# A change to a kernel

A Trainium2 kernel in raw Bass. Each change is traced through the code before it is run; then its result is given, and at the end why.

## The inputs

From the reference program:

~~~python
D_MODEL = 1024
BATCH = 1
SEQ = 256
DEPTH = 1
DEC_BATCH = 1
DEC_SEQ = 1024
PAST_LEN = 128
HEAD_DIM = 64
MIX_WIDTH = D_MODEL
ATTN_WIDTH = MIX_WIDTH // 2
GMLP_WIDTH = MIX_WIDTH - ATTN_WIDTH
N_ATTN_HEADS = ATTN_WIDTH // HEAD_DIM
N_GMLP_GROUPS = GMLP_WIDTH // HEAD_DIM
IN_PROJ_WIDTH = 3 * ATTN_WIDTH + 2 * GMLP_WIDTH
GMLP_CHUNK = 128
DILATED_BRANCHES = ((128, 1), (512, 4), (2048, 16))
ATTN_BLOCK = 64
N_REL_BUCKETS = 32
REL_MAX_DISTANCE = 1024
N_EXPERTS = 16
EC_CAPACITY_FACTOR = 2
D_FF_EXPERT = 2816
DEEPNORM_ALPHA = (2 * DEPTH) ** 0.25
DEEPNORM_BETA = (8 * DEPTH) ** -0.25
LN_EPS = 1e-5
kernel_name = 'hybrid_dilated_attn_gmlp_ec_moe_encoder'
_drawn_inputs = setup_inputs
def setup_inputs(seed: int = 0) -> dict:
    key = jax.random.key(seed)
    ks = jax.random.split(key, 20)
    f32 = jnp.float32
    nrm = lambda k, shape, s: jax.random.normal(k, shape, f32) * s
    return {
        'x_prompt': nrm(ks[0], (BATCH, SEQ, D_MODEL), 1.0),
        'x_sample': nrm(ks[1], (DEC_BATCH, DEC_SEQ, D_MODEL), 1.0),
        'rel_bias_table': nrm(ks[2], (N_REL_BUCKETS, N_ATTN_HEADS), 0.5),
        'w_in': nrm(ks[3], (DEPTH, D_MODEL, IN_PROJ_WIDTH), D_MODEL ** -0.5),
        'b_in': nrm(ks[4], (DEPTH, IN_PROJ_WIDTH), 0.02),
        'gmlp_ln_g': 1.0 + nrm(ks[5], (DEPTH, GMLP_WIDTH), 0.02),
        'gmlp_ln_b': nrm(ks[6], (DEPTH, GMLP_WIDTH), 0.02),
        'gmlp_w_s': nrm(ks[7], (DEPTH, N_GMLP_GROUPS, GMLP_CHUNK, GMLP_CHUNK), GMLP_CHUNK ** -0.5),
        'gmlp_b_s': 1.0 + nrm(ks[8], (DEPTH, N_GMLP_GROUPS, GMLP_CHUNK), 0.02),
        'w_out': nrm(ks[9], (DEPTH, MIX_WIDTH, D_MODEL), MIX_WIDTH ** -0.5 * DEEPNORM_BETA),
        'ln1_g': 1.0 + nrm(ks[10], (DEPTH, D_MODEL), 0.02),
        'ln1_b': nrm(ks[11], (DEPTH, D_MODEL), 0.02),
        'w_router': nrm(ks[12], (DEPTH, D_MODEL, N_EXPERTS), D_MODEL ** -0.5),
        'w_gate': nrm(ks[13], (DEPTH, N_EXPERTS, D_MODEL, D_FF_EXPERT), D_MODEL ** -0.5),
        'w_up': nrm(ks[14], (DEPTH, N_EXPERTS, D_MODEL, D_FF_EXPERT), D_MODEL ** -0.5),
        'w_down': nrm(ks[15], (DEPTH, N_EXPERTS, D_FF_EXPERT, D_MODEL), D_FF_EXPERT ** -0.5 * DEEPNORM_BETA),
        'ln2_g': 1.0 + nrm(ks[16], (DEPTH, D_MODEL), 0.02),
        'ln2_b': nrm(ks[17], (DEPTH, D_MODEL), 0.02),
    }
def setup_inputs(seed=0):
    import zlib
    import numpy as np
    out = dict(_drawn_inputs(seed))
    spreads = {}
    factors = {'b_in': 4.726,
     'gmlp_ln_g': 28.297,
     'gmlp_ln_b': 29.089,
     'gmlp_b_s': 32.613,
     'ln1_b': 2.676,
     'ln2_g': 8.137,
     'ln2_b': 8.21,
     'rel_bias_table': 5.874,
     'ln1_g': 2.688}
    for name, (base, spread) in spreads.items():
        noise = np.random.default_rng([zlib.crc32(name.encode()), seed]).standard_normal(out[name].shape)
        drawn = base * np.exp(spread * noise) if base else spread * noise
        out[name] = __import__('jax').numpy.asarray(drawn.astype(out[name].dtype))
    for name, factor in factors.items():
        out[name] = (out[name] * factor).astype(out[name].dtype)
    return out
~~~

## The kernel

This version passes the check below. Parts that the changes do not touch are left out, as marked.

~~~python
import math
from contextlib import ExitStack
import numpy as np
import concourse.bass as bass
from concourse import mybir
F32 = mybir.dt.float32
F32R = mybir.dt.float32r
U32 = mybir.dt.uint32
ALU = mybir.AluOpType
ACT = mybir.ActivationFunctionType
AX_X = mybir.AxisListType.X
P = 128
D = 1024
KT = D // P
L_PROMPT, L_SAMPLE = 256, 1024
TOKENS = L_PROMPT + L_SAMPLE
TILES = TOKENS // P
PT = L_PROMPT // P
HEADS, HD = 8, 64
AW = HEADS * HD
E_IN = 5 * AW
EXPERTS, FF = 16, 2816
FT = FF // P
CAP_P, CAP_S = 2 * L_PROMPT // EXPERTS, 2 * L_SAMPLE // EXPERTS
# ... lines 25 to 27 left out
N_BUCKETS, MAX_DIST = 32, 1024
REL = 2 * L_SAMPLE
# ... lines 30 to 32 left out
CHUNKS = [(c, min(CHUNK, FF - c)) for c in range(0, FF, CHUNK)]
NC = len(CHUNKS)
# ... lines 35 to 40 left out
QUARTER = 256
# ... lines 42 to 58 left out
def relative_rows():
# ... lines 60 to 67 left out
    rows = np.zeros((N_BUCKETS + 1, REL), np.float32)
    rows[bucket, np.arange(REL)] = 1.0
    rows[N_BUCKETS] = np.where(count > 0, np.log(np.maximum(count, 1)), MASKED)
    return rows
def build(nc, a, outs):
# ... lines 73 to 80 left out
    with ExitStack() as ctx:
        def sem(name):
            return ctx.enter_context(nc.semaphore(name))
        psum = ctx.enter_context(nc.psum_tensor("banks", [P, 8, 512], F32))
        HI, LO = 0, 1
        def place(name, start, *shape, dt=F32):
            with ExitStack() as alone:
                if start:
                    alone.enter_context(nc.sbuf_tensor(name + "_below", [P, start], F32))
                return alone.enter_context(nc.sbuf_tensor(name, [P, *shape], dt))[(slice(None),) * (1 + len(shape))]
# ... lines 91 to 110 left out
        def q_tile(et):
            return qT_first[:, et, :] if et < 3 else qT_last[:, 0, :]
        relT = [place(f"relT{i}", at, BIAS_W) for i, at in enumerate((30720, 4352))]
        scored = place("scored", 6272, 2, L_SAMPLE)
        probs = [place(f"probs{i}", at, L_SAMPLE) for i, at in enumerate((8320, 9344, 10368, 11392))]
        probsT = [place(f"probsT{i}", at, KT, P) for i, at in enumerate((12416, 13440, 14464, 15488))]
        q_parts = [place(f"q_parts{i}", at, TOKENS, dt=F32R) for i, at in enumerate((0, 16512))]
# ... lines 118 to 123 stand in the diff
        ln1_g, ln1_b = ln1[:, 0, :], ln1[:, 1, :]
        wr = place("w_router", 27648, KT, 32)
        lpart = place("logit_parts", 27904, P)
        addup = place("sum_of_four", 28032, EXPERTS)
        x_again = place("x_again", 16384, 2, D)
        wout_front = place("wout_parts_front", 0, 8, D, dt=F32R)
        wout_back = place("wout_parts_back", 37888, 8, D, dt=F32R)
        catT = place("catT_parts", 28672, 2, 2, KT, P, dt=F32R)
# ... lines 132 to 134 left out
        x1T = place("x1T", 14336, 2, KT, P)
        aff_a = place("aff_rows", 18432, L_SAMPLE // 2)
        aff_b = place("aff_rows_next", 16384, L_SAMPLE // 2)
# ... lines 138 to 171 left out
        ident = place("ident", 52480, P)
# ... lines 173 to 182 left out
        den = place("den", 52784, 8)
        rden = place("rden", 52800, 4)
# ... lines 185 to 191 left out
        s_job = sem("job_done")
        s_free = {"act": sem("freed_by_act"), "dve": sem("freed_by_dve")}
        s_rel_out, s_relT = sem("rel_stored"), [sem(f"relT_in{i}") for i in range(2)]
        s_gelu = sem("gelu_done")
        s_stat, s_rstd, s_vn = sem("stats_done"), sem("rstd_ready"), sem("vn_ready")
        s_pool = sem("pool_chain")
# ... lines 198 to 205 stand in the diff
        s_kq, s_rest = sem("qk_high"), sem("qk_rest")
        s_dup = [[sem(f"parts_in{i}{j}") for j in range(2)] for i in range(2)]
        s_zero = sem("zero_rows")
        s_catTc, s_mix = sem("catT_copied"), sem("mix_done")
        s_res = sem("resid_done")
        s_x1, s_ax1, s_x1st = sem("x1_ready"), sem("ax1_ready"), [sem(f"x1_stored{i}") for i in range(2)]
# ... lines 212 to 238 left out
        CH = [(0, 512), (512, 512), (1024, 256)]
# ... lines 240 to 255 left out
        for n, (_, _, eng) in enumerate(jobs):
            freed.append(1 + sum(e == eng for _, _, e in jobs[:n]))
# ... lines 258 to 262 left out
        PAIRS = L_SAMPLE // P // 2
        ROUNDS = HEADS * PAIRS
        PER_HEAD = 2 * PAIRS + 1
        SHORT_ROUND = 1
        S_TILE = PT
        def tile_no(R, i):
            h, r = divmod(R, PAIRS)
# ... lines 270 to 282 stand in the diff
                pair_uses += [("scores", tile_no(R, 0)), ("scores", tile_no(R, 1))]
            if short_scored_in(R - 2):
                pair_uses += [("turned", short_no((R - 2) // PAIRS))]
            if 1 <= R <= ROUNDS:
                pair_uses += [("turned", tile_no(R - 1, 0)), ("turned", tile_no(R - 1, 1))]
        bank_pair = {use: 2 * (n % 3) for n, use in enumerate(pair_uses)}
        used_before = {use: pair_uses[n - 3] for n, use in enumerate(pair_uses) if n >= 3}
        value_groups = []
        for R in range(ROUNDS):
            if R == ROUNDS - 2:
                value_groups.append((short_no(HEADS - 1),))
            value_groups.append((tile_no(R, 0), tile_no(R, 1)))
            if short_scored_in(R - 1) and R < ROUNDS - 2:
                value_groups.append((short_no((R - 1) // PAIRS),))
        group_of = {n: g for g, tiles in enumerate(value_groups) for n in tiles}
        taken_out = [2 * g for g in range(len(value_groups))]
        def value_bank(R):
            return 7 if R == ROUNDS - 1 else 6
        PIECES = [(0, L_PROMPT), (L_PROMPT, L_SAMPLE)]
        OF_PIECE = [slice(L_SAMPLE, TOKENS), slice(0, L_SAMPLE)]
        def parts_col(token):
            return (token - L_PROMPT) % TOKENS
# ... lines 305 to 312 left out
        HIGH_STEPS = [(what, piece) for piece in (1, 0) for what in ("k", "q")]
        HIGH_AT = {0: (0,), 1: (1,), 2: (2, 3)}
        REST_STEPS = [(what, c) for what in ("k", "q") for c in range(L_PROMPT, TOKENS, L_PROMPT)] + \
# ... lines 316 to 336 left out
        def unit_src(e, u):
            if u < GU_UNITS:
                c, ks, kind = chunk_of(u)
                c0, n = CHUNKS[c]
# ... lines 341 to 347 left out
        def _(sp):
# ... lines 349 to 358 left out
            sp.dma_start(gln_g, a["gmlp_ln_g"][0:1, :].to_broadcast([P, AW])).then_inc(s_const, 16)
            sp.dma_start(gln_b, a["gmlp_ln_b"][0:1, :].to_broadcast([P, AW])).then_inc(s_const, 16)
# ... lines 361 to 363 left out
            sp.dma_start(v_bias, a["b_in"][0:1, 2 * AW:3 * AW].to_broadcast([P, AW])).then_inc(s_const, 16)
# ... lines 365 to 368 left out
            for i in range(2):
                for e in range(AW // P):
                    sp.dma_start(bsT[HD * i:HD * i + HD, e, :],
                                 a["gmlp_b_s"][0, 2 * e + i:2 * e + i + 1, :].to_broadcast([HD, P])).then_inc(s_bs, 16)
            load_win(2)
            sp.wait_ge(s_free["dve"], freed[rel_jobs[-1]])
            sp.dma_start(rel_d[:, :], rel_bias[0:HEADS, :]).then_inc(s_rel_out, 16)
            for n in range(3, len(WUNITS)):
                load_win(n)
            def load_relT(h):
                if h >= 2:
                    sp.wait_ge(s_scored, PER_HEAD * (h - 1))
# ... lines 381 to 387 left out
            for i, name in enumerate(("ln1_g", "ln1_b")):
                sp.dma_start(ln1[:, i, :], a[name][0:1, :].to_broadcast([P, D])).then_inc(s_ln1, 16)
# ... lines 390 to 395 left out
            def copy_parts(h, piece):
# ... lines 397 to 400 left out
                sp.dma_start(k_high[slot][there, cols].bitcast(F32), k_high[slot][here, cols].bitcast(F32)).then_inc(done, 16)
                if piece == 1:
                    sp.wait_ge(s_kq, len(HIGH_STEPS) * (h - 1) + HIGH_STEPS.index(("q", piece)) + 1)
                    sp.dma_start(by_tiles(q_again[slot][there, :].bitcast(F32)),
                                 by_tiles(q_parts[slot][here, cols].bitcast(F32))[:, again_tiles(h), :]).then_inc(done, 16)
                sp.wait_ge(s_rest, len(REST_STEPS) * (h - 1) + REST_OF_PIECE[piece]["k"])
                for half in (here, there)[0:1 + piece]:
                    sp.dma_start(k_low[slot][half, cols].bitcast(F32), kT[here, h // 2, tokens]).then_inc(done, 16)
                sp.wait_ge(s_rest, len(REST_STEPS) * (h - 1) + REST_OF_PIECE[piece]["q"])
                sp.dma_start(q_parts[slot][there, cols].bitcast(F32), q_tile(h // 2)[here, tokens]).then_inc(done, 16)
# ... lines 411 to 421 left out
            for piece in range(2):
                sp.wait_ge(s_dup[1][piece], PARTS_IN[piece] * (HEADS // 2))
            sp.dma_start(wout[:, 6:8, :], w_rows[:, 6:8, :]).then_inc(s_wout, 16)
            sp.dma_start(wout[:, 0:4, :], w_rows[:, 0:4, :]).then_inc(s_wout, 16)
            sp.wait_ge(s_pv, len(value_groups))
            load_x(0)
            load_x(1)
            for t in range(TILES):
# ... lines 430 to 432 left out
                rows = slice(tile_at(t) * P, (tile_at(t) + 1) * P)
                sp.dma_start(x1_d[rows, :], x1[:, t % 2]).then_inc(s_x1st[t % 2], 16)
                sp.wait_ge(s_ax1, t + 1)
                sp.dma_start(acc_d[rows, :], ax1[:, t % 2]).then_inc(s_x1st[t % 2], 16)
# ... lines 437 to 448 left out
            for i, name in enumerate(("ln2_g", "ln2_b")):
                sp.dma_start(ln2[:, i, :], a[name][0:1, :].to_broadcast([P, D])).then_inc(s_ln2, 16)
# ... lines 451 to 456 left out
        def _(pe):
# ... lines 458 to 460 left out
            def job(name):
                n = jn[0]
                assert jobs[n][0] == name
                if n >= 8:
                    eng, c = jobs[n - 8][2], freed[n - 8]
                    if c > waited[eng]:
                        pe.wait_ge(s_free[eng], c)
                        waited[eng] = c
# ... lines 469 to 474 left out
            def turn_x(t):
                pe.wait_ge(s_x[t], 16)
                for i in range(2):
                    bank, _ = job("xT")
# ... lines 479 to 481 left out
            def rows_unit(name, w, t):
                bank, _ = job(name)
# ... lines 484 to 497 left out
            for i in range(4):
                bank, _ = job("rel")
# ... lines 500 to 502 left out
            for i in range(2):
                bank, _ = job("ws")
# ... lines 505 to 507 left out
            for u, (name, half, _) in enumerate(WUNITS):
                if u == 0:
                    continue
                if (name, half) == ("v", 0):
                    pe.wait_ge(s_free["act"], freed[rel_jobs[-1] + 2])
                    for t in range(TILES):
                        bank, _ = job("gm")
# ... lines 515 to 521 left out
                if name in ("q", "k", "gu"):
                    for _ in range(6):
                        bank, (et, c) = job(name)
                        j, (c0, cn) = et % 2, CH[c]
                        for k in range(KT):
                            last = three_parts(bank[:, 0:cn], lambda p: w[:, p, k, j * P:(j + 1) * P],
                                               lambda p: x_parts[:, p, k, c0:c0 + cn], k == 0, k == KT - 1)
                        last.then_inc(s_job, 1)
                else:
                    for t in range(TILES):
                        rows_unit(name, w, t)
            freed_in_all = {eng: sum(e == eng for _, _, e in jobs) for eng in ("act", "dve")}
            pe.wait_ge(s_free["act"], freed_in_all["act"] - 2)
            pe.wait_ge(s_free["dve"], freed_in_all["dve"])
# ... lines 536 to 542 stand in the diff
                    pe.wait_ge(s_sh[piece], 3 + piece)
                    pe.wait_ge(s_sl[piece], 2 + piece)
                else:
                    pe.wait_ge(s_dup[h % 2][piece], PARTS_IN[piece] * ((h + 1) // 2))
            def scores(R):
                h, r = divmod(R, PAIRS)
                if r == 0:
                    parts_ready(h, 1)
                first = [0, 0]
                for i in range(2):
                    first[i] = pair_free(("scores", tile_no(R, i)))
                    q0 = (2 * r + i) * P
# ... lines 555 to 572 stand in the diff
                        q = q_parts[h % 2][half, tile * P:(tile + 1) * P] if i == h % 2 else q_again[h % 2][half, r * P:(r + 1) * P]
# ... lines 574 to 589 stand in the diff
                else:
                    pe.wait_ge(s_scored, short_no(HEADS - 1) + 1)
                for k in range(KT):
                    for i in range(2):
                        last = nc.tensor.matmul(psum[HD * i:HD * i + HD, bank, 0:P], v_rows[:, S_TILE + k, h * HD:(h + 1) * HD],
                                                probsT[tiles[i] % 4][:, k, :], start=k == 0, stop=k == KT - 1)
# ... lines 596 to 602 stand in the diff
                    for j in range(PT):
                        last = nc.tensor.matmul(psum[HD * j:HD * j + HD, 6, P:2 * P], v_rows[:, k, h * HD:(h + 1) * HD],
# ... lines 605 to 610 stand in the diff
                if R >= 2:
                    values(R - 2)
                if short_scored_in(R - 3):
                    short_values((R - 3) // PAIRS)
                if short_scored_in(R - 2):
                    turn_probs(short_no((R - 2) // PAIRS), PT * PT)
# ... lines 617 to 626 stand in the diff
                    pe.wait_ge(s_catTc, t + 1)
                    if t >= 2:
                        pe.wait_ge(s_res, t - 1)
                for n, k in enumerate(W_ORDER):
                    if t == 0 and j == 0:
                        pe.wait_ge(s_ol, n + 1)
                    if j == 0 and n == 2 and t >= 2:
                        logits(t - 2)
                    if j == 1 and n == KT // 2 and t >= 1:
                        x1_transposes(t - 1)
                    last = three_parts(psum[:, 2 + 2 * (t % 2) + j, :], lambda p: catT[:, p, t % 2, k, :],
                                       lambda p: w_out_part(p, k)[:, j * 512:(j + 1) * 512], n == 0, n == KT - 1)
                if j == 1:
                    last.then_inc(s_mix, 1)
            def x1_transposes(t):
                pe.wait_ge(s_x1, t + 1)
                if t == 0:
                    pe.wait_ge(s_att, 2 * len(value_groups))
# ... lines 645 to 662 left out
            def aff_transpose(t):
# ... lines 664 to 666 left out
                nc.tensor.transpose(psum[:, 1, 0:P], aff[:, t % 2, :], ident).then_inc(s_affT, 1)
# ... lines 668 to 683 left out
            nc.tensor.transpose(psum[:, 1, 0:80], top_idf[0:80, :], ident[0:80, 0:80]).then_inc(s_topT, 1)
# ... lines 685 to 687 left out
            nc.tensor.transpose(psum[:, 2, 0:80], id4[0:80, :], ident[0:80, 0:80]).then_inc(s_topT, 1)
# ... lines 689 to 740 left out
            def hidden_transposes(e, c):
# ... lines 742 to 747 left out
                nc.tensor.transpose(psum[0:n // 4, up_bank, 0:P], hid_p[:, c % 2, 0:n // 4], ident).then_inc(s_hT, 1)
# ... lines 749 to 796 left out
        def _(act):
            act.dma_start(rowb, a["b_in"][0:1, 4 * AW:5 * AW].to_broadcast([P, AW])).then_inc(s_rowb, 16)
            act.dma_start(table[0:N_BUCKETS, :], a["rel_bias_table"]).then_inc(s_rel_in, 16)
            def split_win(u):
# ... lines 801 to 803 left out
                nc.scalar.copy(win_parts[:, HI, u % 2], win_raw[:, u % 2]).then_inc(s_wh, 1)
            def first_high(piece):
                (c0, cn), (here, there) = PIECES[piece], halves(0)
                tokens, cols = slice(c0, c0 + cn), OF_PIECE[piece]
                nc.scalar.copy(k_high[0][here, cols], kT[here, 0, tokens]).then_inc(s_sh[piece], 1)
                nc.scalar.copy(q_parts[0][here, cols], q_tile(0)[here, tokens]).then_inc(s_sh[piece], 1)
                nc.scalar.copy(k_high[0][there, cols], kT[here, 0, tokens]).then_inc(s_sh[piece], 1)
# ... lines 811 to 815 left out
            for n, (name, arg, eng) in enumerate(jobs):
# ... lines 817 to 836 left out
                bank = psum[:, n % 8, :]
                if name == "gu":
                    et, c = arg
                    c0, cn = CH[c]
# ... lines 841 to 843 left out
                    nc.scalar.activation(gmT[:, et, c0:c0 + cn], bank[:, 0:cn], ACT.Gelu_apprx_tanh, bias=b_u[:, et:et + 1],
                                         scale=1.0).then_inc(s_free["act"], 1)
                elif name == "ws":
                    nc.scalar.copy(wsT[:, arg], bank.rearrange("p (g q) -> p g q", q=P)).then_inc(s_free["act"], 1)
                else:
                    et, c = arg
                    c0, cn = CH[c]
                    if name == "k" and arg == (0, 0):
                        nc.scalar.mul(b_qk[:, 0:4], b_qk[:, 0:4], -(HD ** -0.5)).then_inc(s_bq, 1)
# ... lines 853 to 856 left out
                    nc.scalar.activation(dst, bank[:, 0:cn], ACT.Identity, bias=b,
                                         scale=-(HD ** -0.5) if name == "q" else 1.0).then_inc(s_free["act"], 1)
# ... lines 859 to 861 left out
            def split_high(h, step):
                what, piece = HIGH_STEPS[step]
                c0, cn = PIECES[piece]
                here = halves(h)[0]
                if h >= 2 and step == 0:
                    act.wait_ge(s_qk, (PAIRS + 1) * (h - 1))
                src = (q_tile(h // 2) if what == "q" else kT[:, h // 2, :])[here, c0:c0 + cn]
                nc.scalar.copy((q_parts if what == "q" else k_high)[h % 2][here, OF_PIECE[piece]], src).then_inc(s_kq, 1)
            def probs_copy(n, blocks):
                act.wait_ge(s_pt, n + 1)
                if n >= 4:
                    act.wait_ge(s_pv, group_of[n - 4] + 1)
                b = bank_pair["turned", n]
                src = psum[:, b:b + 2, :].rearrange("p b (k c) -> p (b k) c", c=P)[:, 0:blocks, :]
                nc.scalar.copy(probsT[n % 4][:, 0:blocks, :], src).then_inc(s_ptc, 1)
            def exponent(n):
# ... lines 878 to 896 stand in the diff
                tokens = slice(tile_at(t) * P, (tile_at(t) + 1) * P)
                nc.scalar.copy(catT[:, HI, t % 2, 4:8], gmT[:, :, tokens])
                nc.scalar.copy(catT[:, HI, t % 2, 0:4], attT[:, :, tokens]).then_inc(s_ch, 1)
            def wout_high(k):
                nc.scalar.copy(w_out_part(HI, k), wout[:, k, :]).then_inc(s_oh, 1)
            act.wait_ge(s_free["act"], sum(e == "act" for _, _, e in jobs))
            act.wait_ge(s_job, len(jobs))
            first_high(0)
            for R in range(ROUNDS + 1):
# ... lines 906 to 911 stand in the diff
                    probs_copy(short_no((R - 2) // PAIRS), PT * PT)
                if R == ROUNDS - 1:
# ... lines 914 to 920 stand in the diff
                    short_exponents(R // PAIRS)
                if R // PAIRS + 1 < HEADS:
                    for step in HIGH_AT.get(R % PAIRS, ()):
                        split_high(R // PAIRS + 1, step)
                if R == ROUNDS - PAIRS:
                    act.wait_ge(s_wout_gm, 16)
                    act.wait_ge(s_qk, (PAIRS + 1) * (HEADS - 1))
# ... lines 928 to 933 stand in the diff
                if k == 2:
                    act.wait_ge(s_pv, len(value_groups))
                if k == 3:
                    act.wait_ge(s_ol, W_ORDER.index(1) + 1)
                wout_high(k)
            act.wait_ge(s_att, 2 * len(value_groups))
            for t in range(TILES + 2):
                if t >= 2:
# ... lines 942 to 945 left out
                    nc.scalar.copy(lpart, psum[:, 1, 0:P]).then_inc(s_lpc, 1)
# ... lines 947 to 949 left out
                    nc.scalar.activation(aff_e[:, m % 2], psum[:, 1, 0:EXPERTS], ACT.Exp, bias=smx[:, m % 2:m % 2 + 1], scale=1.0,
                                         accum_out=ssum[:, m % 2:m % 2 + 1]).then_inc(s_sexp, 1)
                if t + 1 < TILES:
                    cat_copy(t + 1)
                if 1 <= t <= TILES:
# ... lines 955 to 962 left out
                    nc.scalar.copy(x1T[:, m % 2], psum[:, 6:8, :].rearrange("p b (k c) -> p (b k) c", c=P)).then_inc(s_x1Tc, 1)
            def xs_copy(e):
                banks = xs_banks(e)
                for b in range(2):
                    act.wait_ge(s_xsT, 2 * e + b + 1)
                    nc.scalar.copy(xs_parts[:, HI, 4 * b:4 * b + 4, :], psum[:, banks[b], :].rearrange("p (k c) -> p k c", k=4)).then_inc(s_xsH, 1)
# ... lines 969 to 985 left out
            def hidden_high(e, c):
# ... lines 987 to 989 left out
                nc.scalar.copy(h_parts[:, HI, f0:f0 + nf, :], psum[:, gate_bank, 0:nf * P].rearrange("p (f s) -> p f s", s=P)).then_inc(s_hh, 1)
# ... lines 991 to 993 left out
                else:
                    quarters = psum[0:64, up_bank, 0:P].rearrange("p (f i s) -> p f i s", i=2, s=CAP_P)
                    nc.scalar.copy(h_short[0:64, f0:f0 + 2, :], quarters[:, :, 0, :])
                    nc.scalar.copy(h_short[64:P, f0:f0 + 2, :], quarters[:, :, 1, :]).then_inc(s_hp, 1)
# ... lines 998 to 1003 left out
            def ys_short(e):
                act.wait_ge(s_raw, e * NB + NB)
                nc.scalar.activation(ys_p, psum[:, short_bank(e, NC), 0:QUARTER], ACT.Copy, scale=gates[:, 1, e:e + 1]).then_inc(s_ys, 1)
            def normalise(i):
                act.wait_ge(s_frs, i + 1)
                nc.scalar.activation(fin[i % FIN_RING], fin[i % FIN_RING], ACT.Identity,
                                     bias=nmr[:, i:i + 1], scale=rstd[:, i:i + 1]).then_inc(s_norm, 1)
# ... lines 1011 to 1016 left out
            def unit_high(n):
# ... lines 1018 to 1020 left out
                nc.scalar.copy(w_parts[:, HI, n % SPLIT, :], raw[:, n % RING, :]).then_inc(s_hi, 1)
# ... lines 1022 to 1048 left out
        def _(dve):
            chain = [0]
            def link(ins):
                chain[0] += 1
                ins.then_inc(s_dch, 1)
                dve.wait_ge(s_dch, chain[0])
# ... lines 1055 to 1061 left out
            def gmlp_norm(t):
                dve.wait_ge(s_rstd, t + 1)
                link(nc.vector.scalar_tensor_tensor(vn[:, t, :], vn[:, t, :], mv[:, t, 0:1], gln_g, ALU.subtract, ALU.mult))
                nc.vector.scalar_tensor_tensor(vn[:, t, :], vn[:, t, :], rstd[:, t:t + 1], gln_b, ALU.mult, ALU.add).then_inc(s_vn, 1)
# ... lines 1066 to 1072 left out
            for n, (name, arg, eng) in enumerate(jobs):
# ... lines 1074 to 1079 left out
                bank = psum[:, n % 8, :]
                done = lambda ins: ins.then_inc(s_free["dve"], 1)
# ... lines 1082 to 1123 left out
            def first_low(piece):
# ... lines 1125 to 1127 left out
                low(k_low[0][here, cols], kT[here, 0, tokens], k_high[0][here, cols]).then_inc(s_sl[piece], 1)
                dve.wait_ge(s_sh[piece], 2)
                low(q_parts[0][there, cols], q_tile(0)[here, tokens], q_parts[0][here, cols]).then_inc(s_sl[piece], 1)
                if piece == 1:
                    low(k_low[0][there, cols], kT[here, 0, tokens], k_high[0][here, cols]).then_inc(s_sl[piece], 1)
            def biased(h, qt, src, n, cols, col):
                hi = qt * P + L_SAMPLE - 1
                lo = hi - (cols.stop - cols.start - 1)
                return nc.vector.tensor_tensor_reduce(out=scored[:, n % 2, cols], in0=src, in1=relT[h % 2][:, lo:hi + 1][:, ::-1], scale=1.0,
                                                      scalar=3e38, op0=ALU.add, op1=ALU.min, accum_out=nmx[:, col:col + 1])
            def add_bias(R, i):
                h, r = divmod(R, PAIRS)
                n = tile_no(R, i)
                dve.wait_ge(s_qk, scores_done(R))
                if n >= 2:
                    dve.wait_ge(s_probs, n - 1)
                if r == 0 and i == 0:
                    dve.wait_ge(s_relT[h % 2], 16 * (h // 2 + 1))
                b = bank_pair["scores", n]
                biased(h, 2 * r + i, psum[:, b:b + 2, :].rearrange("p b c -> p (b c)"), n, slice(0, L_SAMPLE), n % 4 * 2).then_inc(s_scored, 1)
            def add_short_bias(h):
                n = short_no(h)
                dve.wait_ge(s_qk, short_scores_done(h))
                dve.wait_ge(s_probs, n - 1)
                for j in range(PT):
# ... lines 1153 to 1175 stand in the diff
                low(catT[:, LO, t % 2, 4:8], gmT[:, :, tokens], catT[:, HI, t % 2, 4:8])
                low(catT[:, LO, t % 2, 0:4], attT[:, :, tokens], catT[:, HI, t % 2, 0:4]).then_inc(s_catTc, 1)
            def wout_low(k):
# ... lines 1179 to 1187 stand in the diff
            for slot in range(2):
                nc.vector.memset(k_low[slot][halves(slot)[1], OF_PIECE[0]].bitcast(F32), 0.0).then_inc(s_zero, 1)
# ... lines 1190 to 1200 stand in the diff
                    dve.wait_ge(s_pv, group_of[short_no((R - 3) // PAIRS)] + 1)
                if R >= 2:
# ... lines 1203 to 1214 stand in the diff
            def layer_norm_1(t):
                dve.wait_ge(s_mix, t + 1)
                dve.wait_ge(s_xa[t % 2], 16 * (t // 2 + 1))
                r = resid[:, t % 2]
                if t >= 2:
                    dve.wait_ge(s_x1, t - 1)
                link_res(nc.vector.scalar_tensor_tensor(r, x_again[:, t % 2], ALPHA, psum[:, 2 + 2 * (t % 2):4 + 2 * (t % 2), :]
                                                        .rearrange("p b c -> p (b c)"), ALU.mult, ALU.add), t)
                dve.wait_ge(s_stat, TILES + t)
                for i in range(2):
                    ins = nc.vector.bn_stats(stats[:, i, :], r[:, i * 512:(i + 1) * 512])
                link(ins)
# ... lines 1227 to 1230 left out
                link(nc.vector.scalar_tensor_tensor(r, r, mv[:, t, 0:1], ln1_g, ALU.subtract, ALU.mult))
# ... lines 1232 to 1237 left out
                nc.vector.scalar_tensor_tensor(x1[:, t % 2], r, rstd[:, t:t + 1], ln1_b, ALU.mult, ALU.add).then_inc(s_x1, 1)
            def link_res(ins, t):
                ins.then_inc(s_res, 1)
                dve.wait_ge(s_res, t + 1)
            def soft_max(t):
# ... lines 1243 to 1246 left out
                nc.vector.tensor_scalar(smx[:, t % 2:t % 2 + 1], lmx, -1.0, None, ALU.mult).then_inc(s_smx, 1)
            def soft_norm(t):
# ... lines 1249 to 1251 left out
                dve.wait_ge(s_aff, t) if t else dve.wait_ge(s_att, 2 * len(value_groups))
                link(nc.vector.reciprocal(rden[:, 0:1], ssum[:, t % 2:t % 2 + 1]))
                nc.vector.tensor_scalar(aff[:, t % 2, 0:EXPERTS], aff_e[:, t % 2], rden[:, 0:1], None, ALU.mult).then_inc(s_aff, 1)
            def aff_copy(t):
                dve.wait_ge(s_affT, t + 1)
                half, col = divmod(t, 4)
# ... lines 1258 to 1268 left out
            nc.vector.tensor_tensor(addup, addup, ident[:, 96:96 + EXPERTS], ALU.add).then_inc(s_addup, 1)
            dve.wait_ge(s_ol, KT)
# ... lines 1271 to 1332 left out
            nc.vector.tensor_scalar(out_idx[:, 0:1], psum[:, 1, EXPERTS - 1:EXPERTS], -float(L_PROMPT), None, ALU.add).then_inc(s_idx, 1)
# ... lines 1334 to 1338 left out
            def hidden(e, c):
# ... lines 1340 to 1345 left out
                nc.vector.tensor_tensor(hid[:, c % 2, 0:n], sg[:, c % 2, 0:n], up, ALU.mult).then_inc(s_mul, 1)
            def hidden_short(e, c):
# ... lines 1348 to 1351 left out
                nc.vector.tensor_tensor(hid_p[:, c % 2, 0:n4], sg_p[:, c % 2, 0:n4], psum[:, short_bank(e, c), n4:2 * n4], ALU.mult).then_inc(s_mul_p, 1)
# ... lines 1353 to 1357 left out
            def final_stats(i):
# ... lines 1359 to 1362 left out
                for j in range(2):
                    ins = nc.vector.bn_stats(fin_stats[:, j, :], t[:, j * 512:(j + 1) * 512])
# ... lines 1365 to 1393 left out
            def last_stats(rows, count, mv_t):
                for j in range(2):
                    ins = nc.vector.bn_stats(fin_stats[0:count, j, :], rows[0:count, j * 512:(j + 1) * 512])
# ... lines 1397 to 1399 left out
            def last_norm(rows, count, g, ready):
# ... lines 1401 to 1403 left out
                nc.vector.scalar_tensor_tensor(r, r, rstd[0:count, g:g + 1], ln2_b[0:count], ALU.mult, ALU.add).then_inc(s_lfin, 1)
# ... lines 1405 to 1409 left out
            for g in range(4):
                on = slice(32 * g, 32 * g + 32)
                ins = nc.vector.scalar_tensor_tensor(xs_p[0:CAP_P, g * QUARTER:(g + 1) * QUARTER], psum[on, short_bank(EXPERTS - 1, NC), 0:QUARTER],
# ... lines 1413 to 1417 left out
            for half in range(2):
                c = slice(512 * half, 512 * half + 512)
                ins = nc.vector.scalar_tensor_tensor(xs[:, c], psum[:, pair(EXPERTS - 1, NC)[half], :], gates[:, 0, EXPERTS - 1:EXPERTS], xs[:, c],
# ... lines 1421 to 1425 left out
        def _(pool):
            chain = [0]
            def link(ins):
                chain[0] += 1
                ins.then_inc(s_pool, 1)
                pool.wait_ge(s_pool, chain[0])
            nc.gpsimd.memset(ident, 0.0).then_inc(s_ident, 1)
# ... lines 1433 to 1445 left out
            def take_high_away(h, step):
                what, c0 = REST_STEPS[step]
                here, cols = halves(h)[0], slice(c0, c0 + L_PROMPT)
                pool.wait_ge(s_kq, len(HIGH_STEPS) * (h - 1) + HIGH_STEPS.index((what, int(c0 > 0))) + 1)
# ... lines 1450 to 1492 left out
            for i in range(TILES):
                link(final_rstd(i, i, P))
                nc.gpsimd.tensor_scalar(nmr[:, i:i + 1], mv[:, i, 0:1], rstd[:, i:i + 1], -1.0, ALU.mult, ALU.mult).then_inc(s_frs, 1)
# ... lines 1496 to 1528 left out
~~~

## The check

Each version is built for the chip and then run in the instruction-level simulator with its race detector on. The run must end, and the outputs must be finite and agree with the reference within bounds. A version can fail by a data race, a semaphore race, a deadlock, NaN or inf, wrong values, a read of memory that it has not written, or a refusal by the build. The simulator fills memory that was never written with NaN and refuses most reads of bytes that still belong to an earlier tile.

## Change 1, to the kernel above

~~~diff
--- before.py
+++ after.py
@@ -118,6 +118,8 @@
         k_high = [place(f"k_high{i}", at, TOKENS, dt=F32R) for i, at in enumerate((1280, 17792))]
         k_low = [place(f"k_low{i}", at, TOKENS, dt=F32R) for i, at in enumerate((2560, 19072))]
         q_again = [place(f"q_again{i}", at, L_SAMPLE // 2, dt=F32R) for i, at in enumerate((3840, 29952))]
+        inv_den, inv_short, over_den, over_short = (place(name, at, P) for name, at in (("inv_den", 30464), ("inv_den_short", 30592),
+                                                                                       ("over_den", 20352), ("over_den_short", 32640)))
         wout = place("wout_raw", 43008, KT, D)
         attT = place("attT", 20480, HEADS // 2, TOKENS)
         ln1 = place("ln1", 25600, 2, D)
@@ -198,8 +200,10 @@
         s_dch = sem("dve_chain")
         s_bq = sem("bq_scaled")
         s_qk, s_scored, s_probs = sem("qk_done"), sem("scored"), sem("probs_ready")
-        s_soft = sem("probs_normalised")
-        s_pt, s_ptc, s_pv, s_att = sem("probsT_done"), sem("probsT_copied"), sem("pv_done"), sem("att_out")
+        s_inv, s_inv_p = sem("den_inverted"), sem("den_inverted_short")
+        s_turned, s_turned_p = sem("inverse_turned"), sem("inverse_turned_short")
+        s_over, s_over_p = sem("inverse_copied"), sem("inverse_copied_short")
+        s_pt, s_ptc, s_ptd, s_pv, s_att = sem("probsT_done"), sem("probsT_copied_by_act"), sem("probsT_copied_by_dve"), sem("pv_done"), sem("att_out")
         s_wout_gm = sem("wout_gm_in")
         s_wout, s_ln1, s_xa = sem("wout_in"), sem("ln1_in"), [sem(f"x_again{i}") for i in range(2)]
         s_sh, s_sl = [sem(f"first_head_high{i}") for i in range(2)], [sem(f"first_head_low{i}") for i in range(2)]
@@ -270,13 +274,27 @@
             return PER_HEAD * h + 2 * r + i + (r > SHORT_ROUND)
         def short_no(h):
             return PER_HEAD * h + 2 * SHORT_ROUND + 2
+        SECOND = {tile_no(R, 1): R for R in range(ROUNDS)}
+        def copied(eng, n):
+            if n in SECOND:
+                eng.wait_ge(s_ptd, SECOND[n] + 1)
+            else:
+                eng.wait_ge(s_ptc, 1 + sum(m not in SECOND for m in range(n)))
+        def inverse_bank(R):
+            return bank_pair["turned", tile_no(R, 0)] if R == ROUNDS - 1 else 7
+        def round_of(n):
+            return SECOND[n] if n in SECOND else SECOND[n + 1]
+        def den_cols(n):
+            if n in SECOND or n + 1 in SECOND:
+                return 2 * (SECOND.get(n, SECOND.get(n + 1)) % 2) + (n in SECOND)
+            return 4
         def short_scored_in(R):
             return 0 <= R < ROUNDS and R % PAIRS == SHORT_ROUND
         def scores_done(R):
             h, r = divmod(R, PAIRS)
-            return (PAIRS + 1) * h + r + 1 + (r >= SHORT_ROUND)
+            return (PAIRS + 1) * h + r + 1 + (r > SHORT_ROUND)
         def short_scores_done(h):
-            return (PAIRS + 1) * h + SHORT_ROUND + 1
+            return (PAIRS + 1) * h + SHORT_ROUND + 2
         pair_uses = []
         for R in range(ROUNDS + 2):
             if R < ROUNDS:
@@ -536,7 +554,10 @@
             def pair_free(use):
                 if use in used_before:
                     what, n = used_before[use]
-                    pe.wait_ge(s_scored if what == "scores" else s_ptc, n + 1)
+                    if what == "scores":
+                        pe.wait_ge(s_scored, n + 1)
+                    else:
+                        copied(pe, n)
                 return bank_pair[use]
             def parts_ready(h, piece):
                 if h == 0:
@@ -555,18 +576,6 @@
                     for c in range(2):
                         nc.tensor.matmul(psum[:, first[i] + c, :], q_parts[h % 2][:, q0:q0 + P],
                                          k_high[h % 2][:, c * 512:c * 512 + 512], start=True, stop=False)
-                if r == SHORT_ROUND:
-                    parts_ready(h, 0)
-                    if h < 2:
-                        pe.wait_ge(s_zero, h + 1)
-                    if h:
-                        pe.wait_ge(s_scored, short_no(h - 1) + 1)
-                    for j in range(PT):
-                        q0 = parts_col(j * P)
-                        out, q = psum[:, 7, j * L_PROMPT:(j + 1) * L_PROMPT], q_parts[h % 2][:, q0:q0 + P]
-                        nc.tensor.matmul(out, q, k_high[h % 2][:, OF_PIECE[0]], start=True, stop=False)
-                        last = nc.tensor.matmul(out, q, k_low[h % 2][:, OF_PIECE[0]], start=False, stop=True)
-                    last.then_inc(s_qk, 1)
                 for c in range(2):
                     for i in range(2):
                         half, tile = slice(HD * i, HD * i + HD), 2 * r + i
@@ -574,16 +583,46 @@
                         last = nc.tensor.matmul(psum[:, first[i] + c, :], q, k_low[h % 2][half, c * 512:c * 512 + 512],
                                                 start=False, stop=True)
                 last.then_inc(s_qk, 1)
+                if r == SHORT_ROUND:
+                    parts_ready(h, 0)
+                    if h < 2:
+                        pe.wait_ge(s_zero, h + 1)
+                    if h:
+                        pe.wait_ge(s_scored, short_no(h - 1) + 1)
+                    if R >= 2:
+                        pe.wait_ge(s_over, R - 1)
+                    for j in range(PT):
+                        q0 = parts_col(j * P)
+                        out, q = psum[:, 7, j * L_PROMPT:(j + 1) * L_PROMPT], q_parts[h % 2][:, q0:q0 + P]
+                        nc.tensor.matmul(out, q, k_high[h % 2][:, OF_PIECE[0]], start=True, stop=False)
+                        last = nc.tensor.matmul(out, q, k_low[h % 2][:, OF_PIECE[0]], start=False, stop=True)
+                    last.then_inc(s_qk, 1)
             def turn_probs(n, blocks):
-                pe.wait_ge(s_soft, n + 1)
+                pe.wait_ge(s_probs, n + 1)
                 b = pair_free(("turned", n))
                 for k in range(blocks):
                     last = nc.tensor.transpose(psum[:, b + k // 4, k % 4 * P:(k % 4 + 1) * P], probs[n % 4][:, k * P:(k + 1) * P], ident)
                 last.then_inc(s_pt, 1)
+            def turn_inverse(R):
+                pe.wait_ge(s_inv, R + 1)
+                if R:
+                    pe.wait_ge(s_over, R)
+                if short_scored_in(R - 2):
+                    pe.wait_ge(s_over_p, (R - 2) // PAIRS + 1)
+                if short_scored_in(R + 1):
+                    pe.wait_ge(s_scored, short_no((R + 1) // PAIRS) + 1)
+                if R == ROUNDS - 1:
+                    copied(pe, tile_no(R, 0))
+                nc.tensor.transpose(psum[:, inverse_bank(R), 0:P], inv_den, ident).then_inc(s_turned, 1)
+            def turn_short_inverse(h):
+                pe.wait_ge(s_inv_p, h + 1)
+                pe.wait_ge(s_over, PAIRS * h + SHORT_ROUND + 1)
+                nc.tensor.transpose(psum[:, 7, P:2 * P], inv_short, ident).then_inc(s_turned_p, 1)
             def values(R):
                 h = R // PAIRS
                 tiles = tile_no(R, 0), tile_no(R, 1)
-                pe.wait_ge(s_ptc, tiles[1] + 1)
+                copied(pe, tiles[0])
+                copied(pe, tiles[1])
                 bank = value_bank(R)
                 if bank == 6:
                     pe.wait_ge(s_att, taken_out[group_of[tiles[0]]])
@@ -596,7 +635,7 @@
                 last.then_inc(s_pv, 1)
             def short_values(h):
                 n = short_no(h)
-                pe.wait_ge(s_ptc, n + 1)
+                copied(pe, n)
                 if h == HEADS - 1:
                     pe.wait_ge(s_att, taken_out[group_of[n]])
                 for k in range(PT):
@@ -605,6 +644,10 @@
                                                 probsT[n % 4][:, PT * j + k, :], start=k == 0, stop=k == PT - 1)
                 last.then_inc(s_pv, 1)
             for R in range(ROUNDS):
+                if short_scored_in(R - 3):
+                    turn_short_inverse((R - 3) // PAIRS)
+                if R >= 2:
+                    turn_inverse(R - 2)
                 scores(R)
                 if R == 0:
                     pe.wait_ge(s_free["act"], freed_in_all["act"])
@@ -617,10 +660,13 @@
                 if R >= 1:
                     turn_probs(tile_no(R - 1, 0), KT)
                     turn_probs(tile_no(R - 1, 1), KT)
+            turn_short_inverse(HEADS - 1)
+            turn_inverse(ROUNDS - 2)
             short_values(HEADS - 1)
             turn_probs(tile_no(ROUNDS - 1, 0), KT)
             turn_probs(tile_no(ROUNDS - 1, 1), KT)
             values(ROUNDS - 2)
+            turn_inverse(ROUNDS - 1)
             values(ROUNDS - 1)
             def mix(t, j):
                 if j == 0:
@@ -878,19 +924,34 @@
                 act.wait_ge(s_scored, n + 1)
                 if n >= 4:
                     act.wait_ge(s_pt, n - 3)
+                if round_of(n) >= 2:
+                    act.wait_ge(s_inv, round_of(n) - 1)
                 col = n % 4 * 2
                 nc.scalar.activation(probs[n % 4][:, :], scored[:, n % 2, :], ACT.Exp, bias=nmx[:, col:col + 1],
-                                     scale=-1.0, accum_out=den[:, col:col + 1]).then_inc(s_probs, 1)
+                                     scale=-1.0, accum_out=den[:, den_cols(n):den_cols(n) + 1]).then_inc(s_probs, 1)
             def short_exponents(h):
                 n = short_no(h)
                 act.wait_ge(s_scored, n + 1)
                 if n >= 4:
                     act.wait_ge(s_pt, n - 3)
+                if h:
+                    act.wait_ge(s_inv_p, h)
                 for j in range(PT):
                     col, cols = n % 4 * 2 + j, slice(j * L_PROMPT, (j + 1) * L_PROMPT)
                     ins = nc.scalar.activation(probs[n % 4][:, cols], scored[:, n % 2, cols], ACT.Exp, bias=nmx[:, col:col + 1],
-                                               scale=-1.0, accum_out=den[:, col:col + 1])
+                                               scale=-1.0, accum_out=den[:, den_cols(n) + j:den_cols(n) + j + 1])
                 ins.then_inc(s_probs, 1)
+            def over_copy(R):
+                act.wait_ge(s_turned, R + 1)
+                if R:
+                    act.wait_ge(s_att, taken_out[group_of[tile_no(R - 1, 0)]] + 2)
+                nc.scalar.copy(over_den, psum[:, inverse_bank(R), 0:P]).then_inc(s_over, 1)
+            def over_short_copy(h):
+                act.wait_ge(s_turned_p, h + 1)
+                act.wait_ge(s_turned, PAIRS * h + SHORT_ROUND + 2)
+                if h:
+                    act.wait_ge(s_att, taken_out[group_of[short_no(h - 1)]] + 2)
+                nc.scalar.copy(over_short, psum[:, 7, P:2 * P]).then_inc(s_over_p, 1)
             def cat_copy(t):
                 if t >= 2:
                     act.wait_ge(s_mix, t - 1)
@@ -906,6 +967,10 @@
                 if R == ROUNDS - 1:
                     act.wait_ge(s_att, taken_out[group_of[tile_no(ROUNDS - PAIRS, 0)]] + 2)
                     cat_copy(0)
+                if short_scored_in(R - 3):
+                    over_short_copy((R - 3) // PAIRS)
+                if R >= 2:
+                    over_copy(R - 2)
                 if R < ROUNDS:
                     exponent(tile_no(R, 0))
                 if short_scored_in(R - 2):
@@ -914,7 +979,6 @@
                     exponent(tile_no(R, 1))
                 if R >= 1:
                     probs_copy(tile_no(R - 1, 0), KT)
-                    probs_copy(tile_no(R - 1, 1), KT)
                 if R < ROUNDS - 1:
                     exponent(tile_no(R, 1))
                 if short_scored_in(R):
@@ -928,6 +992,7 @@
                     wout_high(4)
                 if R == ROUNDS - 2:
                     wout_high(5)
+            over_copy(ROUNDS - 1)
             act.wait_ge(s_wout, 32)
             act.wait_ge(s_scored, PER_HEAD * HEADS)
             for k in W_ORDER[2:]:
@@ -1153,23 +1218,27 @@
                     cols = slice(j * L_PROMPT, (j + 1) * L_PROMPT)
                     ins = biased(h, j, psum[:, 7, cols], n, cols, n % 4 * 2 + j)
                 ins.then_inc(s_scored, 1)
-            def normalise_probs(n, parts):
-                width = (L_SAMPLE, L_PROMPT)[parts - 1]
-                dve.wait_ge(s_probs, n + 1)
-                if n >= 2:
-                    dve.wait_ge(s_soft, n - 1)
-                r = rden[:, n % 2 * 2:n % 2 * 2 + parts]
-                link(nc.vector.reciprocal(r, den[:, n % 4 * 2:n % 4 * 2 + parts]))
-                for j in range(parts):
-                    pr = probs[n % 4][:, j * width:(j + 1) * width]
-                    ins = nc.vector.tensor_scalar(pr, pr, r[:, j:j + 1], None, ALU.mult)
-                ins.then_inc(s_soft, 1)
-            def attended(h, first_tile, group, bank, c0):
+            def invert(R):
+                dve.wait_ge(s_probs, tile_no(R, 1) + 1)
+                nc.vector.reciprocal(inv_den.rearrange("p (i c) -> p i c", c=HD),
+                                     den[:, 2 * (R % 2):2 * (R % 2) + 2].unsqueeze(2).to_broadcast([P, 2, HD])).then_inc(s_inv, 1)
+            def invert_short(h):
+                dve.wait_ge(s_probs, short_no(h) + 1)
+                nc.vector.reciprocal(inv_short.rearrange("p (i c) -> p i c", c=HD),
+                                     den[:, 4:6].unsqueeze(2).to_broadcast([P, 2, HD])).then_inc(s_inv_p, 1)
+            def second_copy(R):
+                n = tile_no(R, 1)
+                dve.wait_ge(s_pt, n + 1)
+                if n >= 4:
+                    dve.wait_ge(s_pv, group_of[n - 4] + 1)
+                b = bank_pair["turned", n]
+                nc.vector.tensor_copy(probsT[n % 4][:, :, :], psum[:, b:b + 2, :].rearrange("p b (k c) -> p (b k) c", c=P)).then_inc(s_ptd, 1)
+            def attended(h, first_tile, group, bank, c0, scale):
                 dve.wait_ge(s_pv, group + 1)
                 for i in range(2):
-                    t0 = (first_tile + i) * P
-                    nc.vector.tensor_copy(attT[HD * (h % 2):HD * (h % 2) + HD, h // 2, t0:t0 + P],
-                                          psum[HD * i:HD * i + HD, bank, c0:c0 + P]).then_inc(s_att, 1)
+                    t0, rows = (first_tile + i) * P, slice(HD * i, HD * i + HD)
+                    nc.vector.tensor_tensor(attT[HD * (h % 2):HD * (h % 2) + HD, h // 2, t0:t0 + P], psum[rows, bank, c0:c0 + P],
+                                            scale[rows, :], ALU.mult).then_inc(s_att, 1)
             def cat_low(t):
                 dve.wait_ge(s_ch, t + 1)
                 tokens = slice(tile_at(t) * P, (tile_at(t) + 1) * P)
@@ -1179,9 +1248,11 @@
                 dve.wait_ge(s_oh, W_ORDER.index(k) + 1)
                 low(w_out_part(LO, k), wout[:, k, :], w_out_part(HI, k)).then_inc(s_ol, 1)
             def long_attended(R):
-                attended(R // PAIRS, S_TILE + 2 * (R % PAIRS), group_of[tile_no(R, 0)], value_bank(R), 0)
+                dve.wait_ge(s_over, R + 1)
+                attended(R // PAIRS, S_TILE + 2 * (R % PAIRS), group_of[tile_no(R, 0)], value_bank(R), 0, over_den)
             def short_attended(h):
-                attended(h, 0, group_of[short_no(h)], 6, P)
+                dve.wait_ge(s_over_p, h + 1)
+                attended(h, 0, group_of[short_no(h)], 6, P, over_short)
             first_low(1)
             dve.wait_ge(s_job, len(jobs))
             first_low(0)
@@ -1190,11 +1261,7 @@
             nc.vector.memset(wr, 0.0).then_inc(s_wr0, 1)
             for R in range(ROUNDS):
                 add_bias(R, 0)
-                if R >= 1:
-                    normalise_probs(tile_no(R - 1, 1), 1)
                 add_bias(R, 1)
-                if short_scored_in(R - 1):
-                    normalise_probs(short_no((R - 1) // PAIRS), PT)
                 if short_scored_in(R):
                     add_short_bias(R // PAIRS)
                 if short_scored_in(R - 3):
@@ -1203,12 +1270,18 @@
                     long_attended(R - 2)
                 if short_scored_in(R - 3):
                     short_attended((R - 3) // PAIRS)
-                normalise_probs(tile_no(R, 0), 1)
+                if short_scored_in(R - 1):
+                    invert_short((R - 1) // PAIRS)
+                if R >= 1:
+                    invert(R - 1)
+                    second_copy(R - 1)
                 if R == ROUNDS - 2:
                     wout_low(4)
-            normalise_probs(tile_no(ROUNDS - 1, 1), 1)
+            dve.wait_ge(s_turned, ROUNDS - 1)
+            invert(ROUNDS - 1)
             short_attended(HEADS - 1)
             cat_low(0)
+            second_copy(ROUNDS - 1)
             wout_low(5)
             long_attended(ROUNDS - 2)
             long_attended(ROUNDS - 1)
~~~

### Trace

1. Diff inventory.
- Placement: adds `inv_den` 30464, `inv_den_short` 30592, `over_den` 20352, `over_den_short` 32640, each 128 words.
- Semaphores: `s_soft` goes; `s_inv(_p)`, `s_turned(_p)`, `s_over(_p)`, `s_ptd` come.
- Helpers: `SECOND`, `copied`, `inverse_bank`, `round_of`, `den_cols`; `scores_done` and `short_scores_done` swap order.
- PE: `pair_free` uses `copied`; short scores (bank 7) move after the long ones; `turn_probs` waits `s_probs`; inverse transposes go to bank 7, and for the last round into a turned bank.
- ACT: den columns and waits change; `over_copy` and `over_short_copy` are added; second tiles are no longer copied.
- DVE: `normalise_probs` goes; `invert`, `invert_short`, `second_copy` come; `attended` multiplies by a scale; the tail is reordered.

2. Space. `q_again1` ends at 29952+512 = 30464, and the two inverses fill 30464 to 30720, where `relT0` starts. `k_low1` ends at 19072+1280 = 20352; `attT` starts at 20480. `BIAS_W` is not printed, but `relT1` at 4352 stops before `scored` at 6272, so at most 1920, and `relT0` ends by 32640. `catT` covers 28672 to 32768: HI slot 1 is 29696 to 30720 (over the inverses), LO slot 1 is 31744 to 32768 (over `over_short`). Can `cat_copy(1)` overwrite a live inverse? It follows `act.wait_ge(s_att, 2 * len(value_groups))`, reached only after every inverse was turned, copied and used. `cat_low(1)` is later still. Lines 91 to 110 and 132 to 134 are not printed.

3. Numbering. PAIRS=4, PER_HEAD=9: head 0 has tiles 0,1 | 2,3 | short 4 | 5,6 | 7,8. `SECOND` is {1:0, 3:1, 6:2, 8:3, 10:4, ...}. ACT copies 0, 2, 4, 5, 7; `copied` asks 1, 2, 3, 4, 5 of `s_ptc`, in ACT's order. DVE's `second_copy(R)` raises `s_ptd` to R+1. For short 4, neither 4 nor 5 is in `SECOND`, so `den_cols` gives 4.

4. `s_qk`. PE now increments long r=0 (1), r=1 (2), short (3), r=2 (4), r=3 (5). `scores_done(1)` = 2, `short_scores_done(0)` = 3, `scores_done(2)` = 4. Whole-head waits of 5 per head are unchanged. Closed.

5. Den. Could ACT overwrite a sum before the reciprocal? Rounds alternate columns 0-1 and 2-3; `exponent` of round R waits `s_inv` >= R-1, so `invert(R-2)` is done. The short pair 4-5 waits `s_inv_p` >= h. `invert` waits `s_probs` for tile (R,1), a fresh sum. `den` has 8 columns.

6. `inv_den` is one buffer. May `invert(R-1)` overwrite it under PE's transpose? In DVE loop R, `long_attended(R-2)` comes first with `s_over` >= R-1; `over_copy(R-2)` waited `s_turned` >= R-1. At the tail, `dve.wait_ge(s_turned, ROUNDS - 1)` covers turn 30. `inv_short` for h is rewritten at loop 4h+2, after `short_attended(h-1)` at loop 4h waited `s_over_p` >= h.

7. Layout and operands. `inv_den[p, 64i+c]` is 1/den_i[p]; transposed, partition 64i+c holds the inverse by query p. `values` puts tile i at partitions 64i..64i+63 with queries along columns, so `scale[rows, :]` matches. The multiply has one PSUM input and one SBUF input with equal start partitions; the Trainium skill's PSUM page allows at most one tensor input from PSUM. The reciprocal's source repeats a column by a zero step; only a read repeats.

8. `over_den` reuse: `over_copy(R)` waits `s_att` for group R-1 plus 2, hence both DVE reads of round R-1. `over_short_copy(h)` waits likewise for h-1. Closed.

9. Bank 7, first trips. Short scores are written in PE loop 1; `turn_inverse(0)` in loop 2 waits `s_scored` >= 5, the short bias read. `turn_inverse(1)` waits `s_over` >= 1; `turn_inverse(2)` comes in loop 4, just after `turn_short_inverse(0)`, which waited `s_over` >= 2. Does PE write columns 0:128 while ACT reads 128:256? The PSUM page says same bank and quadrant collides at any address. `over_short_copy(0)` waits `s_turned` >= 3, so both writes are over. `turn_inverse(3)` in loop 5 waits `s_over` >= 3 and `s_over_p` >= 1. The short scores of head 1 wait `s_over` >= 4. That order repeats for every head.

10. Bank 7, last trips. Turn short 7 waits `s_over` >= 30 and turn 30 the same; ACT's short copy waits `s_turned` >= 31. `turn_inverse(31)` waits `s_over` >= 31, `s_over_p` >= 8 and `copied` tile 70, then writes tile 70's bank. There are 136 pair uses; tile 70 is use 134, pair 4-5, and tile 71 is use 135, pair 0-1. So ACT reads bank 4 while DVE may read 0-1. `values(31)` writes bank 7 after those waits in PE order. `mix(1)` writes 4-5 only after `s_catTc` >= 2, reached through ACT's `cat_copy(1)` after `over_copy(31)`. `mix(0)` uses 2-3, tile 69's pair; `values(30)` waited for that copy.

11. Pair reuse with the split copies. Uses run s0 s1 | s2 s3 t0 t1 | s5 s6 t2 t3 | s7 s8 t4 t5 t6 | s9 s10 t7 t8 | s11 s12 t9 t10. t2 waits t1 (DVE loop 1), t4 waits t3 (DVE loop 2), t7 waits t6 (DVE loop 3), t9 waits t8 (DVE loop 4): each before PE's loop. s9 and s10 wait t4 and t5, ACT loop 3.

12. `probsT` slots. `second_copy` waits the group of n-4. Tile 8 asks short 4's group, PE loop 4; the copy is in DVE loop 4. Tile 71 asks short 67's group; `short_values(7)` is issued before turn 71. `probs` reuse: `exponent(n)` waits `s_pt` >= n-3, so tile n-4 was read. No in-place normalise remains, so `s_probs` is the correct wait for a turn.

13. Deadlock in a middle trip, R=5. PE: turn 3 needs `invert(3)` (DVE loop 4) and the ACT copies of loop 4; long scores; short scores need `over_copy(3)`. ACT loop 5 starts with that, needing turn 3 and `long_attended(2)` of DVE loop 4. DVE then biases 11, 12 and short 13, and takes out round 3 after `over_copy(3)`. `second_copy(4)` waits turns at PE's loop end, which wait only earlier copies and scores s11. No cycle.

14. Tail. DVE: turned 31 comes from PE's turn 30 (needs `invert(30)`, loop 31). `invert(31)` needs exponent 71, ACT loop 31. `short_attended(7)` needs ACT loop 32's copy. `cat_low(0)` needs `cat_copy(0)`, whose `s_att` is round 28. `second_copy(31)` needs turn 71, whose pair waits tile 68, copied in ACT loop 31. `long_attended(30)` needs `values(30)`, freed by short 7. `over_copy(31)` then waits that, and `long_attended(31)` follows. PE's turn 31 waits only `invert(31)`, `over_copy(30)` and tile 70's copy. It drains.

15. Group order of `s_att`: PE ends 29, short 7, 30, 31; DVE takes out 29, short 7, 30, 31. `values(30)` waits all earlier groups on bank 6. Each new semaphore has one incrementing engine.

16. Weighing. No fault was found. The riskiest access is the bank 7 sharing in loop 4h+4, closed by `act.wait_ge(s_turned, PAIRS * h + SHORT_ROUND + 2)`. What stays open is unprinted placements and the broadcast form. The forecast is a pass.

Verdict before the run: it passes the check (chance of passing: 86 in 100).

### Result

The version passed the check. It also gave the right result on a Trainium2 chip.

## Why change 1 passed

A near version failed with a data race:

~~~text
PsumBankConflict: PSUM bank conflict (core 0): PE WRITE(banks) and the earlier Activation READ(banks) both use PSUM bank 6, partitions 0-31, and nothing orders them: the earlier instruction is Activation instruction #108 and engine PE is only synchronized with Activation instructions through #103.
Prior Instruction I-19636 : ACT TensorCopy wait:S[inverse_turned]>=1 out=[dt.float32@over_den_set:[[128, 128], [1, 128]]] in=[dt.float32@banks_set+3328:[[4096, 128], [1, 128]]]  update:S[inverse_copied]++1
[cut]
~~~

From that version to this one (the hunks that bear on the fault; 7 others are left out):

~~~diff
--- before.py
+++ after.py
@@ -281,4 +281,6 @@
             else:
                 eng.wait_ge(s_ptc, 1 + sum(m not in SECOND for m in range(n)))
+        def inverse_bank(R):
+            return bank_pair["turned", tile_no(R, 0)] if R == ROUNDS - 1 else 7
         def round_of(n):
             return SECOND[n] if n in SECOND else SECOND[n + 1]
@@ -594,4 +584,18 @@
                                                 start=False, stop=True)
                 last.then_inc(s_qk, 1)
+                if r == SHORT_ROUND:
+                    parts_ready(h, 0)
+                    if h < 2:
+                        pe.wait_ge(s_zero, h + 1)
+                    if h:
+                        pe.wait_ge(s_scored, short_no(h - 1) + 1)
+                    if R >= 2:
+                        pe.wait_ge(s_over, R - 1)
+                    for j in range(PT):
+                        q0 = parts_col(j * P)
+                        out, q = psum[:, 7, j * L_PROMPT:(j + 1) * L_PROMPT], q_parts[h % 2][:, q0:q0 + P]
+                        nc.tensor.matmul(out, q, k_high[h % 2][:, OF_PIECE[0]], start=True, stop=False)
+                        last = nc.tensor.matmul(out, q, k_low[h % 2][:, OF_PIECE[0]], start=False, stop=True)
+                    last.then_inc(s_qk, 1)
             def turn_probs(n, blocks):
                 pe.wait_ge(s_probs, n + 1)
@@ -604,10 +608,15 @@
                 if R:
                     pe.wait_ge(s_over, R)
-                nc.tensor.transpose(psum[:, 6, 2 * P:3 * P], inv_den, ident).then_inc(s_turned, 1)
+                if short_scored_in(R - 2):
+                    pe.wait_ge(s_over_p, (R - 2) // PAIRS + 1)
+                if short_scored_in(R + 1):
+                    pe.wait_ge(s_scored, short_no((R + 1) // PAIRS) + 1)
+                if R == ROUNDS - 1:
+                    copied(pe, tile_no(R, 0))
+                nc.tensor.transpose(psum[:, inverse_bank(R), 0:P], inv_den, ident).then_inc(s_turned, 1)
             def turn_short_inverse(h):
                 pe.wait_ge(s_inv_p, h + 1)
-                if h:
-                    pe.wait_ge(s_over_p, h)
-                nc.tensor.transpose(psum[:, 6, 3 * P:4 * P], inv_short, ident).then_inc(s_turned_p, 1)
+                pe.wait_ge(s_over, PAIRS * h + SHORT_ROUND + 1)
+                nc.tensor.transpose(psum[:, 7, P:2 * P], inv_short, ident).then_inc(s_turned_p, 1)
             def values(R):
                 h = R // PAIRS
@@ -636,11 +645,11 @@
                 last.then_inc(s_pv, 1)
             for R in range(ROUNDS):
+                if short_scored_in(R - 3):
+                    turn_short_inverse((R - 3) // PAIRS)
+                if R >= 2:
+                    turn_inverse(R - 2)
                 scores(R)
                 if R == 0:
                     pe.wait_ge(s_free["act"], freed_in_all["act"])
-                if R >= 2:
-                    turn_inverse(R - 2)
-                if short_scored_in(R - 3):
-                    turn_short_inverse((R - 3) // PAIRS)
                 if R >= 2:
                     values(R - 2)
@@ -937,10 +946,11 @@
                 if R:
                     act.wait_ge(s_att, taken_out[group_of[tile_no(R - 1, 0)]] + 2)
-                nc.scalar.copy(over_den, psum[:, 6, 2 * P:3 * P]).then_inc(s_over, 1)
+                nc.scalar.copy(over_den, psum[:, inverse_bank(R), 0:P]).then_inc(s_over, 1)
             def over_short_copy(h):
                 act.wait_ge(s_turned_p, h + 1)
+                act.wait_ge(s_turned, PAIRS * h + SHORT_ROUND + 2)
                 if h:
                     act.wait_ge(s_att, taken_out[group_of[short_no(h - 1)]] + 2)
-                nc.scalar.copy(over_short, psum[:, 6, 3 * P:4 * P]).then_inc(s_over_p, 1)
+                nc.scalar.copy(over_short, psum[:, 7, P:2 * P]).then_inc(s_over_p, 1)
             def cat_copy(t):
                 if t >= 2:
~~~

The easiest place to break is the PSUM bank holding the turned inverse.

In the near version it lay in bank 6, columns 256:384. The message's ACT read offset 3328 is 6*512 + 256, with `inverse_turned` >= 1, so it is `over_copy(0)`. PE wrote bank 6 with nothing ordering it after that read. The PE instruction is not named; likely it is a matmul of `values(0)`, which waits for the probsT copies and `s_att`, not for `s_over`.

The deciding rule is the message's: a shared bank and partitions need an order. The Trainium skill's PSUM page agrees that disjoint columns of one bank and quadrant still collide.

This version moves the inverse out of the value bank. `inverse_bank` returns 7, while `value_bank` is 6 for all rounds but the last. There `values` takes bank 7 and the inverse takes tile 70's turned bank, 4.

Bank 7's other writers are held back. Short scores wait `pe.wait_ge(s_over, R - 1)`. `turn_inverse` waits for earlier `s_over`, `s_over_p` and the short scores' `s_scored`. `turn_short_inverse` waits `s_over`. `over_short_copy` waits `s_turned` >= 4h+3, so the next long transpose has ended before ACT reads. Before `values(31)`, `turn_inverse(31)` has waited `s_over` >= 31 and `s_over_p` >= 8.

The trace in hindsight. The forecast was right. Steps 9 and 10 decided it: they order the short scores, the turned inverses and `values(31)` in bank 7, and the last inverse in bank 4. They never state that bank 6 holds no inverse, which follows only from step 1's list of banks and is what the near version's run shows matters.

Step 13 is false in "wait only earlier copies and scores s11": turns 9 and 10 also wait `s_probs` >= 10 and 11, met by ACT loop 4. Step 14 is false in "waits only `invert(31)`, `over_copy(30)` and tile 70's copy": `s_over_p` >= 8 is waited too, as step 10 says. Neither makes a cycle. Step 10's "ACT reads bank 4 while DVE may read 0-1" allows an overlap that cannot occur: `over_copy(31)` waits for `long_attended(30)`, which DVE runs after `second_copy(31)`. PE's transpose into bank 4 can overlap that read, and the banks differ.

Step 2 rested on unprinted placements and step 16 left the broadcast form of step 7 open; the simulator pass and the correct chip result settle both for this version.

To carry over. When a small PE result is parked in spare columns of a PSUM bank, check that every later PE write to that bank and quadrant either comes after a wait that covers the reader's read, directly or through other engines, or is itself waited for by the reader before its read, as `over_short_copy` does with `s_turned`, because disjoint columns do not separate accesses in the same bank and quadrant.
